# Hybrid attention with gated merge, then a product-key expert layer

A Trainium2 kernel in Tile, and a series of changes to it. Each change is traced through the code, then its result is given.

The kernel projects the input, scaled by `gmix`, through `w_in`, mostly with `project`, where ScalarE and a second engine split each fp32 weight into high and low parts and the PE runs three matmul passes. Two kinds of attention head, the output merge, the residual and the expert queries follow, and tokens past the first 128 go through a dense loop while the first 128 gather expert rows by indirect DMA. Side work is written as generators in `Lanes`: `project` calls `lanes.piece()` after each quarter of its contraction, and a generator's step is held by a wait. From the first head on, the PE and GpSimd (Pool) keep the order of the code, and `main_loop` runs under a fully manual schedule. Slots of tagged tiles and tracked reads and writes order the engines and the DMAs.

## The inputs

The reference program's inputs, by name, type and shape:

~~~text
x: float32 [1, 512, 2048]
meta_tokens: float32 [16, 2048]
norm_mix: float32 [1, 2048]
w_in: float32 [1, 2048, 7176]
b_forget: float32 [1, 8]
fox_q_gain: float32 [1, 128]
fox_k_gain: float32 [1, 128]
sb_out_gain: float32 [1, 1024]
fox_out_gain: float32 [1, 1024]
w_out: float32 [1, 2048, 2048]
norm_ffn: float32 [1, 2048]
peer_w_query: float32 [1, 2048, 2048]
peer_sub_keys: float32 [1, 8, 2, 128, 128]
peer_u: float32 [1, 16384, 2048]
peer_v: float32 [1, 16384, 2048]
~~~

## The kernel

This version passes the check below. Parts that the changes do not touch are left out, as marked.

~~~python
import math
from contextlib import ExitStack
import concourse.bass as bass
import concourse.tile as tile
from concourse import mybir
from concourse.masks import make_identity
from concourse._compat import with_exitstack
F32 = mybir.dt.float32
F32R = mybir.dt.float32r
F16 = mybir.dt.float16
BF16 = mybir.dt.bfloat16
I32 = mybir.dt.int32
U32 = mybir.dt.uint32
AF = mybir.ActivationFunctionType
OP = mybir.AluOpType
AX = mybir.AxisListType
PSUM = bass.MemoryType.PSUM
DRAM = bass.MemoryType.DRAM
P = 128
T = 512
NM = 16
S = T + NM
D = 2048
KD = D // P
NH = 8
NTB = T // P
TOPK = 16
PH = 8
TD0 = 128
TD = T - TD0
NDB = TD // P
EPS = 1e-6
NEG = -1e30
H = D // 2
GB = 32
NGB = TD // GB
GSC = 2.0 ** 15
NPRE = 32
GWAIT = 16
JC = 4
LEAD = 4
class Lanes:
    def __init__(self):
        self.q = {}
    def add(self, lane, gen, wait, m=False):
        self.q.setdefault(lane, []).append([gen, wait, m])
    def busy(self, lane):
        return bool(self.q.get(lane))
    def _step(self, lane):
        t = self.q[lane][0]
        try:
            t[1], t[2] = next(t[0])
        except StopIteration:
            self.q[lane].pop(0)
            return True
        return False
# ... lines 57 to 69 left out
    def catch_up(self, lane, n):
        while len(self.q.get(lane, ())) > n:
            self._step(lane)
    def drain(self):
        while any(self.q.values()):
            for lane in list(self.q):
                if self.q[lane]:
                    self._step(lane)
@with_exitstack
def hymba_peer(ctx: ExitStack, tc: tile.TileContext, xT, w_in, w_fl, b_fg, g_mix, g_q, g_k, g_merge,
# ... lines 80 to 82 left out
    def pool(name, bufs=1, **kw):
        return tc.tile_pool(name=name, bufs=bufs, **kw)
# ... lines 85 to 90 left out
    g_scr = scr.tile([NGB, P, P, GB], F32, name="g_scr")
    a_scr = scr.tile([NPRE, P, TD], F32, name="a_scr")
    h_scr = scr.tile([T, D], F32, name="h_scr")
    nc.scalar.preload_act_table_set("natural_log_exp_and_others")
    ident = cst.tile([P, P], F32, name="ident")
    make_identity(nc, ident)
    identb = cst.tile([P, P], BF16, name="identb")
# ... lines 98 to 102 left out
    ones = cst.tile([P, P], F32, name="ones")
    nc.vector.memset(ones, 1.0)
    eps = cst.tile([P, 1], F32, name="eps")
    nc.vector.memset(eps, EPS)
    tmpc = tmpp.tile([P, P], F32, name="tmpc")
    nones = fc.tile([P, P], F32R, name="nones")
    nc.vector.memset(tmpc, -1.0)
    nc.vector.tensor_copy(nones, tmpc)
    ntri = fc.tile([P, P], F32R, name="ntri")
    tmpd = tmpp.tile([P, P], F32, name="tmpd")
# ... lines 113 to 115 left out
    msb = fc.tile([P, 2 * P], BF16, name="msb")
# ... lines 117 to 119 left out
    mfx = fc.tile([P, P], BF16, name="mfx")
# ... lines 121 to 123 left out
    sel = fc.tile([NH, NH], F32R, name="sel")
    self32 = tmpp.tile([NH, NH], F32, name="self32")
# ... lines 126 to 129 left out
    iota16 = cst.tile([P, TOPK], F32, name="iota16")
    nc.gpsimd.iota(iota16, pattern=[[1, TOPK]], base=0, channel_multiplier=0,
                   allow_small_or_imprecise_dtypes=True)
    iotar = tmpp.tile([P, P], F32, name="iotar")
    nc.gpsimd.iota(iotar, pattern=[[1, P]], base=0, channel_multiplier=0,
                   allow_small_or_imprecise_dtypes=True)
    iotah = cst.tile([P, P], F16, name="iotah")
    nc.vector.tensor_copy(iotah, iotar)
    tmp.close()
    gmix = cst.tile([P, KD], F32, name="gmix")
    gffn = cst.tile([P, KD], F32, name="gffn")
    gmer = cst.tile([P, KD], F32, name="gmer")
    gq = cst.tile([P, 1], F32, name="gq")
    gqs = cst.tile([P, 1], F32, name="gqs")
    scale = 1.0 / math.sqrt(P)
    gk = cst.tile([P, 1], F32, name="gk")
    bfg = cst.tile([NH, 1], F32, name="bfg")
    def rsqrt(pl, ss, n, shape, tag):
        def tl(n):
            if callable(pl):
                return pl(shape, F32, n + tag)
            return pl.tile(shape, F32, name=n + tag, tag=n, bufs=1)
# ... lines 152 to 158 left out
        nc.vector.scalar_tensor_tensor(t, va, -0.5, t, op0=OP.mult, op1=OP.mult)
        nc.vector.scalar_tensor_tensor(y, t, 1.5, y, op0=OP.add, op1=OP.mult)
        return y
    def split(hi, lo, src, lo_eng=None):
        nc.scalar.copy(hi, src)
        (lo_eng or nc.vector).tensor_tensor(lo, src, hi.bitcast(F32), op=OP.subtract)
    lanes = Lanes()
    ordered = {mybir.EngineType.PE, mybir.EngineType.Pool}
    stx = ExitStack()
# ... lines 168 to 171 left out
    def pj(name):
        return psF.tile([P, 512], F32, name=name, tag="pj", bufs=4)
    def pmisc(name):
        return psF.tile([P, 512], F32, name=name, tag="m", bufs=1)
    def project(wsrc, hh, hl, ranges, nm, lo_eng=None, ps=None, hfs=(0, 1)):
        ps = ps or [pj(f"pj_{nm}_{i}") for i in range(len(ranges))]
        for hf in hfs:
            wr = wp.tile([P, KD // 2, P], F32, name=f"wr_{nm}_{hf}", tag="wr", bufs=2)
            nc.sync.dma_start(wr, wsrc[:, hf * 8:hf * 8 + 8, :])
            for qd in range(2):
                wh = wp.tile([P, 4, P], F32R, name=f"wh_{nm}_{hf}{qd}", tag="wh", bufs=4)
                wl = wp.tile([P, 4, P], F32R, name=f"wl_{nm}_{hf}{qd}", tag="wl", bufs=4)
                split(wh, wl, wr[:, qd * 4:qd * 4 + 4, :], lo_eng)
                for kk in range(4):
                    k = hf * 8 + qd * 4 + kk
                    for n, (wt, ht) in enumerate(((wh, hh), (wh, hl), (wl, hh))):
                        for i, (lo, hi) in enumerate(ranges):
                            nc.tensor.matmul(ps[i][:, :hi - lo], wt[:, kk, :], ht[k][:, lo:hi],
                                             start=(k == 0 and n == 0), stop=(k == KD - 1 and n == 2))
                lanes.piece()
        return ps
    with ExitStack() as fctx:
        rawx = ExitStack()
        raw = rawx.enter_context(pool("raw", 16))
        KV = [(0, 264), (264, 528)]
        QR = [(NM, S)]
        raws = [None] * 16
        with ExitStack() as actx:
            at = actx.enter_context(pool("at", 2))
            qk = actx.enter_context(pool("qk", 1))
            def t2(shape, dtype, name):
                return at.tile(shape, dtype, name=name, tag="t2", bufs=15)
            hh, hl = [], []
            flr = raw.tile([P, KD, NH], F32, name="flr", tag="raw")
            flh = raw.tile([P, KD, NH], F32R, name="flh", tag="raw")
            fll = raw.tile([P, KD, NH], F32R, name="fll", tag="raw")
            ssq = raw.tile([P, S], F32, name="ssq", tag="raw")
            rstd = raw.tile([P, S], F32, name="rstd", tag="rstd", bufs=1)
            fps = [psZ.tile([P, 512], F32, name=f"pfl{i}", tag="z") for i in range(2)]
            q0 = pj("pq0")
            wq0 = {}
            for k in range(KD):
                if k % 8 == 0:
                    wr = wp.tile([P, KD // 2, P], F32, name=f"wr_q0_{k}", tag="wr", bufs=2)
                x = raw.tile([P, S], F32, name=f"xr{k}", tag="raw")
                nc.sync.dma_start(x, xT[:, k, :])
                if k == 0:
                    nc.sync.dma_start(gmix, g_mix)
                if k % 8 == 0:
                    for y in range(k, k + 8, 4):
                        nc.sync.dma_start(wr[:, y - k:y - k + 4, :], w_in[0][:, y:y + 4, :])
                        if y == 0:
                            nc.sync.dma_start(flr, w_fl)
                if k % 4 == 0:
                    wh = wp.tile([P, 4, P], F32R, name=f"wh_q0_{k}", tag="wh", bufs=4)
                    wl = wp.tile([P, 4, P], F32R, name=f"wl_q0_{k}", tag="wl", bufs=4)
                    split(wh, wl, wr[:, k % 8:k % 8 + 4, :])
                    if k == 0:
                        split(flh, fll, flr)
                sq = t2([P, S], F32, f"sq{k}")
                nc.scalar.activation(sq, x, AF.Square)
                if k == 0:
                    nc.gpsimd.tensor_copy(ssq, sq)
                else:
                    nc.gpsimd.tensor_tensor(ssq, ssq, sq, op=OP.add)
                xg = t2([P, S], F32, f"xg{k}")
                nc.vector.tensor_scalar(xg, x, gmix[:, k:k + 1], None, op0=OP.mult)
                a = big.tile([P, S], F32R, name=f"hh{k}", tag="hh")
                b = big.tile([P, S], F32R, name=f"hl{k}", tag="hl")
                split(a, b, xg)
                hh.append(a)
                hl.append(b)
                for n, (wt, ft, ht) in enumerate(((wh, flh, a), (wh, flh, b), (wl, fll, a))):
                    se = dict(start=(k == 0 and n == 0), stop=(k == KD - 1 and n == 2))
                    nc.tensor.matmul(q0, wt[:, k % 4, :], ht[:, NM:], **se)
                    for i, (lo, hi) in enumerate(KV):
                        nc.tensor.matmul(fps[i][:NH, :264], ft[:, k, :], ht[:, lo:hi], **se)
            for t, src in ((gq, g_q), (gk, g_k), (bfg, b_fg), (gmer, g_merge), (gffn, g_ffn)):
                nc.sync.dma_start(t, src)
            nc.vector.tensor_scalar(gqs, gq, scale, None, op0=OP.mult)
            for i, (lo, hi) in enumerate(KV):
                pm = pj(f"pss{i}")
                nc.tensor.matmul(pm[:, :264], ones, ssq[:, lo:hi], start=True, stop=True)
                y = rsqrt(t2, pm[:, :264], D, [P, 264], f"n{i}")
                nc.vector.tensor_copy(rstd[:, lo:hi], y)
            stx.close()
            mnx.enter_context(tc.manual_schedule(engines=ordered))
            fb_ = raw.tile([NH, S], F32, name="fb", tag="raw")
# ... lines 260 to 262 left out
            fa_ = raw.tile([NH, S], F32, name="fa", tag="raw")
# ... lines 264 to 268 left out
            fc_ = raw.tile([NH, S], F32, name="fc", tag="raw")
            nc.vector.tensor_tensor_scan(fc_, fb_, fa_, 0.0, op0=OP.mult, op1=OP.add)
            fch = qk.tile([NH, S], F32R, name="fch")
            fcl = qk.tile([NH, S], F32R, name="fcl")
            split(fch, fcl, fc_)
            ssg = [raw.tile([P, T], F32, name=f"ssg{i}", tag="ssm", bufs=2) for i in range(2)]
            def qk_tiles(h):
                r = {}
                for nm, w in (("q", T), ("k", S)):
                    r[nm + "h"] = at.tile([P, w], F32R, name=f"{nm}h{h}", tag=nm + "h")
                    r[nm + "l"] = at.tile([P, w], F32R, name=f"{nm}l{h}", tag=nm + "l")
                return r
            def v_natural(c, ps, vh, vl):
                vt = t2([P, S], F32, f"vt{c}")
                for i, (lo, hi) in enumerate(KV):
                    nc.vector.tensor_tensor(vt[:, lo:hi], ps[i][:, :264], rstd[:, lo:hi], op=OP.mult)
                def g():
                    pm = pmisc(f"pv{c}").rearrange("p (b d) -> p b d", d=P)
                    for b in range(4):
                        nc.tensor.transpose(pm[:, b, :], vt[:, NM + b * P:NM + b * P + P], ident)
                    split(vh[:, :4, :], vl[:, :4, :], pm)
                    yield 1, True
                    pm = pmisc(f"pvm{c}")
                    nc.tensor.transpose(pm[:NM, :P], vt[:, :NM], ident)
                    split(vh[:NM, 4, :], vl[:NM, 4, :], pm[:NM, :P])
                return g()
            def v_tiles(c):
                lanes.catch_up("att", 1)
                return (at.tile([P, 5, P], F32R, name=f"vh{c}", tag="vh"),
                        at.tile([P, 5, P], F32R, name=f"vl{c}", tag="vl"))
            def finish_head(c, po):
                r = raw.tile([P, T], F32, name=f"o{c}", tag="raw")
                raws[c] = r
                nc.scalar.copy(r, po)
                sg = ssg[c // 8]
                if c % 8 == 0:
                    nc.gpsimd.tensor_tensor(sg, r, r, op=OP.mult)
                else:
                    sq = t2([P, T], F32, f"osq{c}")
                    nc.gpsimd.tensor_tensor(sq, r, r, op=OP.mult)
                    nc.gpsimd.tensor_tensor(sg, sg, sq, op=OP.add)
            def pass3(ah, al, bh, bl):
                return ((ah, bh), (ah, bl), (al, bh))
            units = [(P, 512, [(2, 0, 256), (3, 256, 256)]), (P, 384, [(1, 0, 128)]),
                     (P, 512, [(0, 0, 0)]), (NM, 512, [(4, 0, 0)])]
            def sb_att(c, q, vh, vl):
                zs, sps, wts = {}, {}, {}
                po = []
                def zmm(ui):
                    rows, w, blks = units[ui]
                    z = zs[ui] = psZ.tile([P, 512], F32, name=f"z{c}_{ui}", tag="z")
# ... lines 320 to 363 left out
                def av(ui):
                    rows, w, blks = units[ui]
                    if ui == 0:
                        po.append(psF.tile([P, 512], F32, name=f"po{c}", tag="o", bufs=1))
                    wh, wl = wts[ui]
                    for bi, (b, off, t0) in enumerate(blks):
                        n = T - t0
                        for pi, (vv, ww) in enumerate(pass3(vh[:rows, b, :], vl[:rows, b, :], wh, wl)):
                            f = ui == 0 and bi == 0 and pi == 0
                            nc.tensor.matmul(po[0][:, t0:], vv, ww[:rows, off:off + n],
                                             start=f, stop=True, skip_group_check=not f)
# ... lines 375 to 393 left out
            def sb_head(h):
                c = h
                q = qk_tiles(c)
                ps = project(w_in[h], hh, hl, QR, f"sq{h}") if h else [q0]
                x = t2([P, T], F32, f"xq{c}")
                nc.vector.scalar_tensor_tensor(x, ps[0], scale, rstd[:, NM:], op0=OP.mult, op1=OP.mult)
                split(q["qh"], q["ql"], x)
                ps = project(w_in[8 + h], hh, hl, KV, f"sk{h}")
                x = t2([P, S], F32, f"xk{c}")
                for i, (lo, hi) in enumerate(KV):
                    nc.vector.tensor_tensor(x[:, lo:hi], ps[i][:, :264], rstd[:, lo:hi], op=OP.mult)
                split(q["kh"], q["kl"], x)
                ps = project(w_in[16 + h], hh, hl, KV, f"sv{h}")
                vh, vl = v_tiles(c)
                lanes.add("misc", v_natural(c, ps, vh, vl), 1, True)
                lanes.add("att", sb_att(c, q, vh, vl), 1)
            def fox_norm(h, nm, ps, rng, gn, q):
                off = rng[0][0]
                xs = []
                for i, (lo, hi) in enumerate(rng):
                    w = hi - lo
                    x = t2([P, 512], F32, f"x{nm}{h}{i}")
                    nc.vector.tensor_tensor(x[:, :w], ps[i][:, :w], rstd[:, lo:hi], op=OP.mult)
                    sq = t2([P, 512], F32, f"xs{nm}{h}{i}")
                    nc.scalar.activation(sq[:, :w], x[:, :w], AF.Square)
                    xs.append((x, sq))
                def g():
                    for i, (lo, hi) in enumerate(rng):
                        w = hi - lo
                        x, sq = xs[i]
                        pm = pmisc(f"pn{nm}{h}{i}")
                        nc.tensor.matmul(pm[:, :w], ones, sq[:, :w], start=True, stop=True)
                        y = rsqrt(t2, pm[:, :w], P, [P, w], f"{nm}{h}{i}")
                        nc.vector.scalar_tensor_tensor(x[:, :w], x[:, :w], gn, y, op0=OP.mult, op1=OP.mult)
                        split(q[nm + "h"][:, lo - off:hi - off], q[nm + "l"][:, lo - off:hi - off], x[:, :w])
                        if i + 1 < len(rng):
                            yield 1, True
                return g()
            def fox_att(h, q, vh, vl):
                c = 8 + h
                pts = [[at.tile([P, T - b * P], F32R, name=f"p{x}{c}{b}", tag=f"p{x}{b}", bufs=1)
# ... lines 435 to 437 left out
                def zmm(tb):
# ... lines 439 to 441 left out
                    for ri, (lo, hi) in enumerate(rngs):
                        z = psZ.tile([P, 512], F32, name=f"fz{c}{tb}{ri}", tag="z")
# ... lines 444 to 453 left out
                    mx = at.tile([P, 4], F32, name=f"mx{c}{tb}", tag="mx", bufs=4)
# ... lines 455 to 459 left out
                    sm = at.tile([P, 4], F32, name=f"sm{c}{tb}", tag="sm", bufs=4)
# ... lines 461 to 464 left out
                    if len(rngs) == 2:
                        nc.vector.tensor_tensor(sm[:, 0:1], sm[:, 0:1], sm[:, 1:2], op=OP.add)
                    nc.vector.reciprocal(sm[:, 2:3], sm[:, 0:1])
                    nc.vector.tensor_scalar(pn[:, :wd], pn[:, :wd], sm[:, 2:3], None, op0=OP.mult)
                def tr(tb):
                    pn = pns[tb]
                    pm = pmisc(f"pt{c}{tb}") if tb < 3 else psZ.tile([P, 512], F32, name=f"pt{c}{tb}", tag="z")
                    for b in range(tb + 1):
                        nc.tensor.transpose(pm[:, b * P:b * P + P], pn[:, NM + b * P:NM + b * P + P], ident)
                    for b in range(tb + 1):
                        o = (tb - b) * P
                        split(pts[0][b][:, o:o + P], pts[1][b][:, o:o + P], pm[:, b * P:b * P + P])
                zmm(0)
                zmm(1)
                yield 2, True
                tr(0)
                zmm(2)
                yield 1, True
                tr(1)
                yield 1, True
                tr(2)
                zmm(3)
                yield 2, True
                tr(3)
                pm = pmisc(f"ptm{c}")
                for tb in range(NTB):
                    nc.tensor.transpose(pm[:NM, tb * P:tb * P + P], pns[tb][:, :NM], ident)
                split(pmt[0], pmt[1], pm[:NM, :])
                yield 2, False
                po = psF.tile([P, 512], F32, name=f"po{c}", tag="o", bufs=1)
                for b in (4, 0, 1, 2, 3):
                    rows = NM if b == 4 else P
                    t0 = 0 if b == 4 else b * P
                    ph, pl_ = (pmt[0], pmt[1]) if b == 4 else (pts[0][b], pts[1][b])
                    for pi, (vv, ww) in enumerate(pass3(vh[:rows, b, :], vl[:rows, b, :], ph, pl_)):
                        f = b == 4 and pi == 0
                        nc.tensor.matmul(po[:, t0:], vv, ww, start=f, stop=True, skip_group_check=not f)
                finish_head(c, po)
            def fox_head(h):
                c = 8 + h
                q = qk_tiles(c)
                for nm, ct, rng, gn in (("q", 24 + h, QR, gqs), ("k", 32 + h, KV, gk)):
                    ps = project(w_in[ct], hh, hl, rng, f"f{nm}{h}")
                    lanes.add("misc", fox_norm(h, nm, ps, rng, gn, q), 1, True)
                ps = project(w_in[40 + h], hh, hl, KV, f"fv{h}")
                vh, vl = v_tiles(c)
                lanes.add("misc", v_natural(c, ps, vh, vl), 1, True)
                lanes.add("att", fox_att(h, q, vh, vl), 1)
            def gate(h, ge):
                ps = project(w_in[48 + h], hh, hl, QR, f"fg{h}", nc.gpsimd)
                nc.vector.tensor_tensor(ge, ps[0], rstd[:, NM:], op=OP.mult)
                nc.scalar.activation(ge, ge, AF.Exp, scale=-1.0)
                nc.vector.tensor_scalar(ge, ge, 1.0, None, op0=OP.add)
                nc.vector.reciprocal(ge, ge)
                nc.vector.tensor_tensor(raws[8 + h], raws[8 + h], ge, op=OP.mult)
            for h in range(NH):
                sb_head(h)
            for h in range(NH):
                fox_head(h)
            for h in range(4):
                gate(h, t2([P, T], F32, f"ge{h}"))
            lanes.drain()
        fcx.close()
        pr = ctx.enter_context(pool("pr", 1, side="right"))
        hbn = pr.tile([P, D], F32, name="hbn")
        acc = pr.tile([P, D], F32, name="acc")
        g0 = pr.tile([P, P], F32, name="g0")
        dots = pr.tile([P, 2, PH, TOPK], F32, name="dots")
        coef = pr.tile([P, PH, TOPK], F32, name="coef")
        idx0 = pr.tile([P, P], I32, name="idx0")
        bh, bl = [], []
        with ExitStack() as mctx:
            mg = mctx.enter_context(pool("mg", 16))
            mt = mctx.enter_context(pool("mt", 2))
            mh, ml = [None] * KD, [None] * KD
            def merge(i):
                ps = psF.tile([P, 512], F32, name=f"pgs{i}", tag="o", bufs=1)
                nc.tensor.matmul(ps, ones, ssg[i], start=True, stop=True)
                rs = rsqrt(mt, ps, NH * P, [P, T], f"g{i}")
                for h in range(NH):
                    c = i * 8 + h
                    m = mt.tile([P, T], F32, name=f"mx{c}", tag="mx", bufs=2)
                    nc.vector.scalar_tensor_tensor(m, raws[c], gmer[:, c:c + 1], rs, op0=OP.mult, op1=OP.mult)
                    mh[c] = mg.tile([P, T], F32R, name=f"mh{c}", tag="mh")
                    ml[c] = raw.tile([P, T], F32R, name=f"ml{c}", tag="raw")
                    split(mh[c], ml[c], m)
                    yield 1, False
            lanes.add("mrg", merge(0), 0)
            for h in range(4, NH):
                gate(h, mt.tile([P, T], F32, name=f"ge{h}", tag="ge"))
            lanes.drain()
            for _ in merge(1):
                pass
            ss2 = mt.tile([P, T], F32, name="ss2", bufs=1)
            def residual(c, ps):
                x = mt.tile([P, T], F32, name=f"xres{c}", tag="mx", bufs=2)
                nc.sync.dma_start(x, xT[:, c, NM:])
                r = mt.tile([P, T], F32, name=f"h2_{c}", tag="h2")
                nc.vector.tensor_tensor(r, ps[0], x, op=OP.add)
                hg = mt.tile([P, T], F32, name=f"hg{c}", tag="hg", bufs=1)
                nc.vector.tensor_scalar(hg, r, gffn[:, c:c + 1], None, op0=OP.mult)
                a = big.tile([P, T], F32R, name=f"bh{c}", tag="hh")
                b = big.tile([P, T], F32R, name=f"bl{c}", tag="hl")
                split(a, b, hg)
                bh.append(a)
                bl.append(b)
                if c == 0:
                    nc.gpsimd.tensor_tensor(ss2, r, r, op=OP.mult)
                else:
                    sq = mt.tile([P, T], F32, name=f"s2q{c}", tag="ge")
                    nc.gpsimd.tensor_tensor(sq, r, r, op=OP.mult)
                    nc.gpsimd.tensor_tensor(ss2, ss2, sq, op=OP.add)
                def g():
                    pm = pmisc(f"ph{c}")
                    for b in range(NTB):
                        nc.tensor.transpose(pm[:, b * P:b * P + P], r[:, b * P:b * P + P], ident)
                    hn = mt.tile([P, T], F32, name=f"hn{c}", tag="hn", bufs=1)
                    nc.scalar.copy(hn, pm)
                    nc.sync.dma_start(h_scr.rearrange("(b p) (c d) -> c p b d", p=P, d=P)[c],
                                      hn.rearrange("p (b d) -> p b d", d=P))
                    yield 1, True
                    pm = pmisc(f"phg{c}")
                    nc.tensor.transpose(pm[:, :P], hg[:, :P], ident)
                    nc.scalar.copy(hbn[:, c * P:c * P + P], pm[:, :P])
                lanes.add("misc", g(), 1, True)
            first = [project(w_out[c], mh, ml, [(0, T)], f"wo{c}", hfs=(0,)) for c in range(3)]
            for c in range(KD):
                ps = project(w_out[c], mh, ml, [(0, T)], f"wo{c}", ps=first[c] if c < 3 else None,
                             hfs=(1,) if c < 3 else (0, 1))
                residual(c, ps)
            q0p = project(w_q[0], bh, bl, [(0, T)], "wq0", hfs=(0,))
            lanes.drain()
            ssf = big.tile([P, T], F32, name="ssf", tag="ssf", bufs=1)
            nc.gpsimd.tensor_copy(ssf, ss2)
        rawx.close()
        hbd = ctx.enter_context(pool("hbd", 1, side="right"))
        dh = [hbd.tile([P, TD], F32R, name=f"dh{k}") for k in range(KD)]
        dl = [hbd.tile([P, TD], F32R, name=f"dl{k}") for k in range(KD)]
        rtx = ExitStack()
        rtp = rtx.enter_context(pool("rtp", 1, side="right"))
        rt = [rtp.tile([P, 4, P], F32, name=f"rt{b}") for b in range(NDB)]
        res = rtp.tile([P, NTB, 3, P], F32, name="res")
        nc.sync.dma_start(acc, h_scr[:P, :])
        with ExitStack() as qctx:
            qp = qctx.enter_context(pool("qp", 2))
            rcol = qp.tile([P, NTB], F32, name="rcol", bufs=1)
            def norm2():
                ps = psF.tile([P, 512], F32, name="ps2", tag="o", bufs=1)
                nc.tensor.matmul(ps, ones, ssf, start=True, stop=True)
                rsf = rsqrt(lambda sh, dt, n: qp.tile(sh, dt, name=n, **(
                    dict(tag="rsf", bufs=1) if n == "rs_yf" else dict(tag="oh"))), ps, D, [P, T], "f")
                yield 2, True
                pm = pmisc("prs").rearrange("p (b t) -> p b t", t=P)
                for b in range(NTB):
# ... lines 619 to 621 left out
                for k in range(KD):
                    yield 3, False
                    x = qp.tile([P, TD], F32, name=f"hd{k}", tag="hd")
                    nc.gpsimd.tensor_tensor(x, bh[k][:, TD0:].bitcast(F32), bl[k][:, TD0:].bitcast(F32),
                                            op=OP.add)
                    nc.gpsimd.tensor_tensor(x, x, rsf[:, TD0:], op=OP.mult)
                    split(dh[k], dl[k], x, nc.gpsimd)
            lanes.add("nrm", norm2(), 1)
            def topk(h, sc):
                v1 = qp.tile([P, NTB, 2, TOPK], F32, name=f"v1_{h}", tag="v1")
                i1 = qp.tile([P, NTB, 2, TOPK], U32, name=f"i1_{h}", tag="i1")
# ... lines 633 to 643 left out
                cd = qp.tile([P, NTB, TOPK, TOPK], F32, name=f"cd_{h}", tag="cd", bufs=1)
                bv = qp.tile([P, NTB, TOPK], F32, name=f"bv_{h}", tag="bv")
                bj = qp.tile([P, NTB, TOPK], U32, name=f"bj_{h}", tag="bj")
# ... lines 647 to 660 left out
                ab = qp.tile([P, 2, NTB * TOPK], U32, name=f"ab_{h}", tag="ab")
                bjf = bj.rearrange("p a b -> p (a b)")
                nc.vector.tensor_scalar(ab[:, 0], bjf, 4, None, op0=OP.logical_shift_right)
                nc.vector.tensor_scalar(ab[:, 1], bjf, 15, None, op0=OP.bitwise_and)
                abf = qp.tile([P, 2, NTB * TOPK], F32, name=f"abf_{h}", tag="abf")
                nc.vector.tensor_copy(abf, ab)
                i1f = qp.tile([P, NTB, 2, TOPK], F32, name=f"i1f_{h}", tag="i1f")
                nc.vector.tensor_copy(i1f, i1)
                hs = slice(h * TOPK, h * TOPK + TOPK)
                for p in range(2):
                    oh = qp.tile([P, NTB * TOPK, TOPK], F32, name=f"oh_{h}{p}", tag="oh")
# ... lines 672 to 679 left out
                gx = qp.tile([P, NTB, TOPK], F32, name=f"gx_{h}", tag="gx")
                nc.vector.tensor_tensor(gx, bv, bv[:, :, 0:1].to_broadcast([P, NTB, TOPK]), op=OP.subtract)
                nc.scalar.activation(gx, gx, AF.Exp)
                gs = qp.tile([P, 2, NTB], F32, name=f"gs_{h}", tag="gs")
# ... lines 684 to 687 left out
            def score(c, qt, key, scs):
                z = psZ.tile([P, 512], F32, name=f"zs{c}", tag="z")
                for b in range(NTB):
                    nc.tensor.matmul(z[:, b * P:b * P + P], qt[:, b * P:b * P + P], key, start=True, stop=True)
                sc = qp.tile([P, NTB, P], F32, name=f"sc{c}", tag="sc", bufs=3)
                for b in range(NTB):
                    nc.scalar.activation(sc[:, b, :], z[:, b * P:b * P + P], AF.Copy, scale=rcol[:, b:b + 1])
                scs.append(sc)
                if len(scs) == 2:
                    topk(c // 2, scs)
                return
                yield
            for h in range(PH):
                scs = []
                for p in range(2):
                    c = 2 * h + p
                    key = qp.tile([P, P], F32, name=f"key{c}", tag="key")
                    nc.sync.dma_start(key, keysT[:, c, :])
                    ps = project(w_q[c], bh, bl, [(0, T)], f"wq{c}", nc.gpsimd if c else None,
                                 ps=None if c else q0p, hfs=(0, 1) if c else (1,))
                    qt = qp.tile([P, T], F32, name=f"qt{c}", tag="qt")
                    nc.scalar.copy(qt, ps[0])
                    lanes.add("misc", score(c, qt, key, scs), 1 if c else 2)
            lanes.drain()
    bigx.close()
    order = [(x, h * TOPK + i) for h in range(PH) for x in range(2) for i in range(TOPK)]
    rows = {}
    def fetch(n):
        if n < len(order):
            x, s = order[n]
            r = rows[n] = gt.tile([P, D], F32, name=f"gr{x}_{s}", tag="gr")
            nc.gpsimd.indirect_dma_start(
                out=r, out_offset=None, in_=(u, v)[x],
                in_offset=bass.IndirectOffsetOnAxis(ap=idx0[:, s:s + 1], axis=0))
    def consume(n):
# ... lines 723 to 729 left out
        for y in range(2):
            c = slice(y * H, y * H + H)
            if x == 0:
                nc.vector.scalar_tensor_tensor(r[:, c], r[:, c], 1.0, hbn[:, c], op0=OP.mult, op1=OP.mult,
                                               accum_out=dots[:, y, h, i:i + 1])
            else:
                nc.vector.scalar_tensor_tensor(acc[:, c], r[:, c], coef[:, h, i:i + 1], acc[:, c],
                                               op0=OP.mult, op1=OP.add)
        if x == 0 and i == TOPK - 1:
            nc.vector.tensor_tensor(coef[:, h, :], dots[:, 0, h, :], dots[:, 1, h, :], op=OP.add)
            nc.scalar.activation(coef[:, h, :], coef[:, h, :], AF.Gelu)
            nc.vector.tensor_tensor(coef[:, h, :], coef[:, h, :], g0[:, h * TOPK:h * TOPK + TOPK], op=OP.mult)
    nwork = len(order)
    done = [0, 0.0]
    def advance(n):
        done[1] += n
        want = min(nwork, int(nwork * done[1] / (0.985 * (2 * P + 2 * (P - NPRE)))))
        while done[0] < want:
            consume(done[0])
            done[0] += 1
    dn = ctx.enter_context(pool("dn", 1))
    vs = ctx.enter_context(pool("vs", 2))
    def dense_a(j):
        ps = psZ.tile([P, 512], F32, name=f"pa{j}", tag="z")
        project(uT[j], dh, dl, [(0, TD)], f"u{j}", nc.gpsimd, ps=[ps])
        g = dn.tile([P, TD], F32, name=f"ga{j}", tag="ga", bufs=2)
        nc.scalar.activation(g, ps[:, :TD], AF.Gelu)
        return g
    gpl = rtx.enter_context(pool("gpl", 1, side="right"))
    def slots():
# ... lines 760 to 762 left out
        for b in range(NDB):
# ... lines 764 to 767 left out
            g16 = gpl.tile([P, P], F16, name=f"g16_{b}", tag="g16")
# ... lines 769 to 773 left out
        for blk in range(NGB):
            st = gpl.tile([P, P, GB], F32, name=f"stg{blk}", tag="stg", bufs=2)
            for q4 in range(GB // 4):
                ohs = []
                for q in range(4):
                    t = blk * GB + q4 * 4 + q
                    b, c = divmod(t, P)
                    oi = gpl.tile([P, P], F16, name=f"oi{t}", tag="oi", bufs=8)
                    nc.vector.tensor_scalar(oi, iotah, rt[b][:, 0, c:c + 1], None, op0=OP.is_equal)
                    oj = gpl.tile([P, 2, P], F16, name=f"oj{t}", tag="oj", bufs=8)
# ... lines 784 to 807 left out
    accd = [vp.tile([P, D], F32, name=f"accd{b}", bufs=1) for b in range(NDB)]
# ... lines 809 to 820 left out
    def kind(t):
        return items[t][0] if 0 <= t < len(items) else ""
    def load(t):
        if t >= len(items):
            return
        k, j = items[t][:2]
        if k != "V":
            if k == "R":
                ga[j] = dn.tile([P, TD], F32, name=f"gb{j}", tag="gb", bufs=2)
                nc.sync.dma_start(ga[j], a_scr[j])
            else:
                wu[j] = [wp.tile([P, KD // 2, P], F32, name=f"wr_u{j}_{x}", tag="wr", bufs=2) for x in range(2)]
                for x in range(2):
                    nc.sync.dma_start(wu[j][x], uT[j][:, x * 8:x * 8 + 8, :])
        else:
            half = items[t][2]
            wv[j, half] = vs.tile([P, H], F32, name=f"vr{half}_{j}", tag="vr", bufs=3)
            nc.sync.dma_start(wv[j, half], v_view[j][:, half * H:half * H + H])
    def load_g(t):
        if kind(t) and kind(t) in "AR" and items[t][1] % 4 == 0:
            j = items[t][1]
            g4[j // 4] = vs.tile([P, NGB, 4, GB], F32, name=f"g4_{j}", tag="g4")
            nc.sync.dma_start(g4[j // 4], g_view[:, :, j:j + 4, :])
    def split_u(j):
        r = []
        for x in range(4):
            wh = wp.tile([P, 4, P], F32R, name=f"wh_u{j}_{x}", tag="wh", bufs=4)
            wl = wp.tile([P, 4, P], F32R, name=f"wl_u{j}_{x}", tag="wl", bufs=4)
            split(wh, wl, wu[j][x // 2][:, x % 2 * 4:x % 2 * 4 + 4, :], nc.gpsimd)
            r.append((wh, wl))
        wu[j] = r
    def split_v(j, half, eng):
        r = []
        for n in range(2):
            vh = vs.tile([P, 512], F32R, name=f"vh{half}{n}_{j}", tag="vh", bufs=4)
            vl = vs.tile([P, 512], F32R, name=f"vl{half}{n}_{j}", tag="vl", bufs=4)
            split(vh, vl, wv[j, half][:, n * 512:n * 512 + 512], eng)
            r.append((vh, vl))
        wv[j, half] = r
    def mm_u(j):
        ps = ga[j] = psZ.tile([P, 512], F32, name=f"pa{j}", tag="z")
        for k in range(KD):
            wh, wl = wu[j][k // 4]
            for n, (wt, ht) in enumerate(((wh, dh), (wh, dl), (wl, dh))):
                nc.tensor.matmul(ps[:, :TD], wt[:, k % 4, :], ht[k], start=(k == 0 and n == 0),
                                 stop=(k == KD - 1 and n == 2))
        del wu[j]
    def mm_v(j, half):
        jj = j % JC
        if jj == 0:
            po["now"] = [[psO.tile([P, 512], F32, name=f"pv{j}{half}{n}{b}", tag=f"pv{n}{b}")
                          for b in range(NDB)] for n in range(2)]
        ph, pl_ = pp[j]
        for n in range(2):
            vh, vl = wv[j, half][n]
            for b in range(NDB):
                bs = slice(b * P, b * P + P)
                for pi, (a, w) in enumerate(((ph, vh), (ph, vl), (pl_, vh))):
# ... lines 879 to 881 left out
    def add_up(j, half):
        c = j // JC
        for n in range(2):
            for b in range(NDB):
                lo = half * H + n * 512
                a = accd[b][:, lo:lo + 512]
                nc.vector.tensor_tensor(a, a, po["now"][n][b], op=OP.add)
                if c == P // JC - 1:
                    nc.sync.dma_start(out[TD0 + b * P:TD0 + b * P + P, lo:lo + 512], a)
    def main_loop():
        load(0)
        load(1)
        load(2)
        load_g(0)
        load(3)
        for b in range(NDB):
            nc.sync.dma_start(accd[b], h_scr[TD0 + b * P:TD0 + b * P + P, :])
        for t in range(2):
            split_u(items[t][1])
        for t in range(len(items) + 1):
            load_g(t + 3)
            load(t + 4)
            prev = items[t - 1] if t else ("",)
            if prev[0] == "V" and prev[1] % JC == JC - 1:
                add_up(*prev[1:])
            if prev[0] == "A":
                g = dn.tile([P, TD], F32, name=f"ga{prev[1]}", tag="ga", bufs=2)
                nc.scalar.activation(g, ga[prev[1]][:, :TD], AF.Gelu)
                ga[prev[1]] = g
            if kind(t + 1) == "V":
                split_v(*items[t + 1][1:], nc.gpsimd if items[t + 1][1] + LEAD < NPRE else None)
            if prev[0] and prev[0] in "AR":
                j = prev[1]
# ... lines 915 to 917 left out
                ph = vp.tile([P, TD], F32R, name=f"ph{j}", tag="ph", bufs=LEAD + JC - 1)
                pl_ = vp.tile([P, TD], F32R, name=f"pl{j}", tag="pl", bufs=LEAD + JC - 1)
                nc.scalar.copy(ph, g)
                pp[j] = ph, pl_
            if t < len(items):
                advance({"A": 2, "V": 1, "R": 0}[kind(t)] if t > LEAD else 0)
            if prev[0] and prev[0] in "AR":
                nc.vector.tensor_tensor(pl_, g, ph.bitcast(F32), op=OP.subtract)
# ... lines 926 to 931 left out
    with tc.manual_schedule():
        main_loop()
        while done[0] < nwork:
            consume(done[0])
            done[0] += 1
        nc.sync.dma_start(out[:P, :], acc)
def arrays_of(i):
    import numpy as np
# ... lines 940 to 942 left out
    a["xT"] = c(x.T.reshape(KD, P, S).transpose(1, 0, 2))
    w = np.asarray(i["w_in"])[0]
    a["w_in"] = c(w[:, :56 * P].reshape(KD, P, 56, P).transpose(2, 1, 0, 3))
    a["w_fl"] = c(w[:, 56 * P:].reshape(KD, P, NH).transpose(1, 0, 2))
    a["b_fg"] = c(np.asarray(i["b_forget"])[0].reshape(NH, 1))
    a["g_mix"] = c(np.asarray(i["norm_mix"])[0].reshape(KD, P).T)
# ... lines 949 to 960 left out
def kernel(**inputs):
# ... lines 962 to 967 left out
    for name, a in arrays.items():
        feeds[f"in_{name}_dram"] = a
        args[name] = nc.dram_tensor(f"in_{name}_dram", a.shape, mybir.dt.from_np(a.dtype),
                                    kind="ExternalInput").ap()
    args["out"] = nc.dram_tensor("out_0_dram", (T, D), F32, kind="ExternalOutput").ap()
# ... lines 973 to 977 left out
~~~

## The check

Each version is built for the chip and then run in the instruction-level simulator with its race detector on. The run must end, and the outputs must be finite and agree with the reference within bounds. A version can fail by a data race (a PSUM bank conflict among them), a semaphore race, a deadlock, NaN or inf, wrong values, a read of memory that it has not written, or a refusal by the build. The simulator fills memory that was never written with NaN and refuses most reads of bytes that still belong to an earlier tile. Tile gives a tile its slot at its first write; tiles of one tag take their slots in the order in which the code first writes them, while other ready work may be reordered; a deadlock over slots is found when the kernel is built.

## Change 1, to the kernel above

~~~diff
--- before.py
+++ after.py
@@ -505,18 +505,20 @@
                 q = qk_tiles(c)
                 for nm, ct, rng, gn in (("q", 24 + h, QR, gqs), ("k", 32 + h, KV, gk)):
                     ps = project(w_in[ct], hh, hl, rng, f"f{nm}{h}")
-                    lanes.add("misc", fox_norm(h, nm, ps, rng, gn, q), 1, True)
+                    lanes.add("misc", fox_norm(h, nm, ps, rng, gn, q), 2 if h == 0 else 1, True)
                 ps = project(w_in[40 + h], hh, hl, KV, f"fv{h}")
                 vh, vl = v_tiles(c)
                 lanes.add("misc", v_natural(c, ps, vh, vl), 1, True)
                 lanes.add("att", fox_att(h, q, vh, vl), 1)
             def gate(h, ge):
-                ps = project(w_in[48 + h], hh, hl, QR, f"fg{h}", nc.gpsimd)
+                lo_eng = None if h < 3 else nc.gpsimd
+                mul_eng = nc.gpsimd if h < 2 else nc.vector
+                ps = project(w_in[48 + h], hh, hl, QR, f"fg{h}", lo_eng)
                 nc.vector.tensor_tensor(ge, ps[0], rstd[:, NM:], op=OP.mult)
                 nc.scalar.activation(ge, ge, AF.Exp, scale=-1.0)
                 nc.vector.tensor_scalar(ge, ge, 1.0, None, op0=OP.add)
                 nc.vector.reciprocal(ge, ge)
-                nc.vector.tensor_tensor(raws[8 + h], raws[8 + h], ge, op=OP.mult)
+                mul_eng.tensor_tensor(raws[8 + h], raws[8 + h], ge, op=OP.mult)
             for h in range(NH):
                 sb_head(h)
             for h in range(NH):
@@ -894,13 +896,14 @@
         load(2)
         load_g(0)
         load(3)
-        for b in range(NDB):
-            nc.sync.dma_start(accd[b], h_scr[TD0 + b * P:TD0 + b * P + P, :])
         for t in range(2):
             split_u(items[t][1])
         for t in range(len(items) + 1):
             load_g(t + 3)
             load(t + 4)
+            if 2 <= t < 2 + NDB:
+                b = t - 2
+                nc.sync.dma_start(accd[b], h_scr[TD0 + b * P:TD0 + b * P + P, :])
             prev = items[t - 1] if t else ("",)
             if prev[0] == "V" and prev[1] % JC == JC - 1:
                 add_up(*prev[1:])
~~~

The change lengthens the first fox head's `fox_norm` wait to 2, has `gate` choose the engine of its low split and final multiply by head, and moves the `accd` loads into `main_loop` iterations 2 to 4. Two things are to be checked: whether `fox_norm` for head 0 writes all of `q` before `fox_att` reads it, and whether each `accd[b]` is loaded before `add_up` first reads it.

`project` calls `lanes.piece()` once per `qd`, so a full projection has four pieces. The last `v_natural` of the `sb_head` loop needs a wait of 1 and a yield of 1, and the four pieces of `fq0` cover both. The `q` norm has one range, so its wait of 2 ends inside `fk0`. The `k` norm has two ranges: 2 + 1 = 3 pieces, against the four of `fv0`. `fox_att` is added only after `fv0`, with a wait of 1. All of `q` is therefore written in the code before `fox_att` reads it.

`NDB` is 3, so iterations 2, 3 and 4 load `accd[0]` to `accd[2]`, each above that iteration's `add_up`. `items[0]` and `items[1]` go to `split_u`, so neither is a `V`. `add_up` needs `prev[1] % JC == JC - 1` and reads `po["now"]`, which `mm_v` makes for an earlier `V` with `jj == 0`. That one sits at index 2 or later, so the first `add_up` comes at `t` of 4 or more, behind all three loads, and VectorE waits for the DMAs. In `gate`, heads 0 and 1 are already finished through the `catch_up` in `v_tiles`, so their multiplies follow their squares on the ordered Pool queue, and the accesses that change engine stay tracked.

Verdict: it passes the check.

Result: the version passed the check.

## Change 2, to the kernel above

~~~diff
--- before.py
+++ after.py
@@ -511,12 +511,12 @@
                 lanes.add("misc", v_natural(c, ps, vh, vl), 1, True)
                 lanes.add("att", fox_att(h, q, vh, vl), 1)
             def gate(h, ge):
-                ps = project(w_in[48 + h], hh, hl, QR, f"fg{h}", nc.gpsimd)
+                ps = project(w_in[48 + h], hh, hl, QR, f"fg{h}")
                 nc.vector.tensor_tensor(ge, ps[0], rstd[:, NM:], op=OP.mult)
                 nc.scalar.activation(ge, ge, AF.Exp, scale=-1.0)
                 nc.vector.tensor_scalar(ge, ge, 1.0, None, op0=OP.add)
                 nc.vector.reciprocal(ge, ge)
-                nc.vector.tensor_tensor(raws[8 + h], raws[8 + h], ge, op=OP.mult)
+                nc.gpsimd.tensor_tensor(raws[8 + h], raws[8 + h], ge, op=OP.mult)
             for h in range(NH):
                 sb_head(h)
             for h in range(NH):
~~~

The change moves the low-part subtraction in `gate`'s projection from GpSimd to VectorE, and the final multiply of `raws[8 + h]` by `ge` from VectorE to GpSimd. Two things are to be checked: whether the multiply comes after `finish_head`'s squares of `raws[8 + h]` and before `merge(1)` reads it, and whether the `ge` slots are released without a cycle through GpSimd's program order.

`finish_head(c)` squares `raws[c]` on GpSimd, and `ordered` keeps Pool in code order. In fox head 7, `v_tiles` calls `lanes.catch_up("att", 1)`, so once that head's `fox_att` is added at most heads 6 and 7 are open. Gates 0 to 3 thus multiply finished heads, and gates 4 to 7 stand behind `lanes.drain()`. Each multiply follows its squares on one in-order queue. Of `raws`, `merge(0)` reads only entries 0 to 7. `merge(1)` comes after all gates, and its VectorE reads wait for the tracked GpSimd writes.

`ge` is first written after `project` returns and last read by the multiply four lines below, with no piece between. Gates 0 to 3 draw on 15 `t2` slots. Gates 4 to 7 share two `ge` slots, so the first write for gate 6 follows the multiply of gate 4. That multiply waits for VectorE's reciprocal, which waits for PE matmuls on `wl` tiles made by VectorE, all earlier in the code. The `s2q` tiles of the same tag come later on Pool. No wait points forward, so no circle forms.

Verdict: it passes the check.

Result: the version passed the check.

## Change 3, on top of change 2

~~~diff
--- before.py
+++ after.py
@@ -592,7 +592,6 @@
                 ps = project(w_out[c], mh, ml, [(0, T)], f"wo{c}", ps=first[c] if c < 3 else None,
                              hfs=(1,) if c < 3 else (0, 1))
                 residual(c, ps)
-            q0p = project(w_q[0], bh, bl, [(0, T)], "wq0", hfs=(0,))
             lanes.drain()
             ssf = big.tile([P, T], F32, name="ssf", tag="ssf", bufs=1)
             nc.gpsimd.tensor_copy(ssf, ss2)
@@ -703,11 +702,10 @@
                     c = 2 * h + p
                     key = qp.tile([P, P], F32, name=f"key{c}", tag="key")
                     nc.sync.dma_start(key, keysT[:, c, :])
-                    ps = project(w_q[c], bh, bl, [(0, T)], f"wq{c}", nc.gpsimd if c else None,
-                                 ps=None if c else q0p, hfs=(0, 1) if c else (1,))
+                    ps = project(w_q[c], bh, bl, [(0, T)], f"wq{c}", nc.gpsimd)
                     qt = qp.tile([P, T], F32, name=f"qt{c}", tag="qt")
                     nc.scalar.copy(qt, ps[0])
-                    lanes.add("misc", score(c, qt, key, scs), 1 if c else 2)
+                    lanes.add("misc", score(c, qt, key, scs), 1)
             lanes.drain()
     bigx.close()
     order = [(x, h * TOPK + i) for h in range(PH) for x in range(2) for i in range(TOPK)]
~~~

The change drops the early half projection `q0p`, runs the whole first `w_q` projection inside the query loop with its low split on GpSimd, and gives every `score` a wait of 1. Two things are to be checked: whether `norm2` writes `rcol` before the first `score` reads it, and whether the first projection's `wl` splits and `norm2`'s GpSimd work can proceed in program order without a deadlock.

`norm2` enters lane `nrm` with a wait of 1, and its first `yield` asks for 2 more. Nothing above that `yield` touches `rcol`, and the loop from `yield 3, False` fills `x`, `dh` and `dl`, so the part with `rcol` is due at the third piece. The `w_q[0]` projection runs both halves after `norm2` is queued, which makes four pieces, and `lanes.drain()` has emptied the other lanes. `score` is added after the fourth and waits one more, so the write of `rcol` precedes its read.

On GpSimd the copy into `ssf` comes first, then the `wl` splits, and `norm2`'s loop later. A `wl` split needs its DMA, ScalarE's `wh` and one of four slots. The previous four belong to `wo15`, whose splits ran on VectorE and whose matmuls are earlier on the PE. The `ps2` matmul needs `ssf`, copied ahead of these splits. `norm2`'s loop needs `rsf`, which follows from `ps2`, and an `hd` slot, which an earlier `split` frees. Every wait points at earlier code, so both ordered queues advance.

Verdict: it passes the check.

Result: the version passed the check.

## Change 4, on top of change 3

~~~diff
--- before.py
+++ after.py
@@ -203,11 +203,13 @@
                 return at.tile(shape, dtype, name=name, tag="t2", bufs=15)
             hh, hl = [], []
             flr = raw.tile([P, KD, NH], F32, name="flr", tag="raw")
+            nc.sync.dma_start(flr, w_fl)
             flh = raw.tile([P, KD, NH], F32R, name="flh", tag="raw")
             fll = raw.tile([P, KD, NH], F32R, name="fll", tag="raw")
+            split(flh, fll, flr)
             ssq = raw.tile([P, S], F32, name="ssq", tag="raw")
             rstd = raw.tile([P, S], F32, name="rstd", tag="rstd", bufs=1)
-            fps = [psZ.tile([P, 512], F32, name=f"pfl{i}", tag="z") for i in range(2)]
+            fps = [pj(f"pfl{i}") for i in range(2)]
             q0 = pj("pq0")
             wq0 = {}
             for k in range(KD):
~~~

The change adds a load of `flr` and a split into `flh` and `fll` ahead of the loop, whose own load and split remain, and takes `fps` from `pj` instead of `psZ`. Two things are to be checked: whether the four `pj` slots can serve `fps`, `q0` and both `pss` tiles without a deadlock, and whether the repeated writes of `flr`, `flh` and `fll` stay ordered with their readers.

`pj` has four slots, and the first writes of its tiles come in the order `q0`, `fps[0]`, `fps[1]`, `pss0`, `pss1`. The first four find free slots. `q0` is held until `sb_head` multiplies it by `rstd[:, NM:]`, so it makes no room. `pss0` does: only `rsqrt` reads it, ahead of the matmul into `pss1`, and afterwards only `y` is used. Its slot then serves `pss1`, and `rstd` is completed. Each tile is one 2 KiB bank, so the clearing by a group's first matmul, which the Trainium skill's "PSUM — Partial Sum Buffer" limits to one bank, reaches no other group.

`flr`, `flh` and `fll` are one tile each, so the second writes take no new slot. The code order is DMA, split, DMA at `y == 0`, split at `k == 0`, then the first matmul on `flh` and `fll`. The second DMA waits for the first split's reads of `flr`, and the second copy waits for that DMA and for the subtraction that reads `flh`. The matmuls follow the second split, and both loads bring the same `w_fl`.

Verdict: it passes the check.

Result: the version passed the check.

## Change 5, on top of change 2

~~~diff
--- before.py
+++ after.py
@@ -511,7 +511,7 @@
                 lanes.add("misc", v_natural(c, ps, vh, vl), 1, True)
                 lanes.add("att", fox_att(h, q, vh, vl), 1)
             def gate(h, ge):
-                ps = project(w_in[48 + h], hh, hl, QR, f"fg{h}")
+                ps = project(w_in[48 + h], hh, hl, QR, f"fg{h}", nc.gpsimd)
                 nc.vector.tensor_tensor(ge, ps[0], rstd[:, NM:], op=OP.mult)
                 nc.scalar.activation(ge, ge, AF.Exp, scale=-1.0)
                 nc.vector.tensor_scalar(ge, ge, 1.0, None, op0=OP.add)
@@ -707,7 +707,7 @@
                                  ps=None if c else q0p, hfs=(0, 1) if c else (1,))
                     qt = qp.tile([P, T], F32, name=f"qt{c}", tag="qt")
                     nc.scalar.copy(qt, ps[0])
-                    lanes.add("misc", score(c, qt, key, scs), 1 if c else 2)
+                    lanes.add("misc", score(c, qt, key, scs), 1)
             lanes.drain()
     bigx.close()
     order = [(x, h * TOPK + i) for h in range(PH) for x in range(2) for i in range(TOPK)]
~~~

The change returns the low split of `gate`'s projection to GpSimd, where the multiply into `raws[8 + h]` remains, and lowers the first `score`'s wait from 2 to 1. Two things are to be checked: whether GpSimd's program order lets each `gate`'s `wl` splits and multiply proceed without a cycle through the PE, and whether `norm2` writes `rcol` before the first `score` reads it.

Each gate puts four `wl` splits and then one multiply on GpSimd. A split that reuses one of the four `wl` slots waits for PE matmuls whose own splits are earlier in the code. The multiply waits for VectorE's reciprocal, which needs that gate's matmuls, fed by splits already ahead of it. The next gate's splits stand behind it and nothing before them needs them, so this order has no circle.

`q0p` runs its half before `norm2` is queued, and the `c == 0` projection has `hfs=(1,)`, so only two pieces pass before `score` is added. `norm2` needs 1 + 2 = 3 pieces to reach the part with `rcol`, which leaves one. `score` now also waits one, so both fall due at the first piece of `c == 1`. Lane `misc` entered `self.q` with the first `sb_head`, `nrm` only here; `drain` walks the lanes in that order, and `piece`, left out above, is read as doing the same. `score` is written first: its `scale=rcol[:, b:b + 1]` reads a tile before its first write, over bytes that still belong to an earlier tile.

Verdict: it reads memory that it has not written, or goes out of bounds.

Result: the version read memory that it had not written, or went out of bounds.

~~~text
RuntimeError: Attempt to read data for sbuf tensor rcol_10694 (id: 1714) accessed memory that's potentially conflicting with
  - ml6_8882 (line 549, id: 1345)
~~~
